# A change to a kernel

A Trainium2 kernel in raw Bass. Each change is traced through the code before it is run; then its result is given, and at the end why.

## The inputs

From the reference program:

~~~python
D_MODEL = 1024
BATCH = 1
SEQ = 512
DEPTH = 2
N_HEADS = 16
HEAD_DIM = 64
A_HEADS = 8
B_HEADS = 8
MOBA_BLOCK = 256
MOBA_TOPK = 3
MOBA_Q_CHUNK = 64
IDX_HEADS = 16
IDX_DIM = 64
DSA_TOPK_MAX = 256
DSA_Q_CHUNK = 128
DILATED_PATTERNS = ((128, 1), (512, 4), (2048, 16))
REL_BUCKETS = 32
REL_MAX_DIST = 128
D_FF = 2816
CONV_WIDTH = 3
RMS_EPS = 1e-6
DEPTH_2 = 1
CTX_LEN = 256
GRID_W = 64
BRANCH_WIDTH = 512
N_BRANCH = 3
A_KV_HEADS = 2
WINDOW = 128
B_KV_HEADS = 2
C_HEADS = 4
C_DK = 128
C_DV = 128
CHUNK = 64
BLOCK = 128
CONV_W = 3
ROPE_THETA = 10000.0
AXIS_ROPE_DIM = HEAD_DIM // 2
N_MOD = 6
EPS = 1e-6
NEG_BIG = -1e30
PROJ_SIZES = (A_HEADS * HEAD_DIM, A_KV_HEADS * HEAD_DIM, A_KV_HEADS * HEAD_DIM,
              B_HEADS * HEAD_DIM, B_KV_HEADS * HEAD_DIM, B_KV_HEADS * HEAD_DIM,
              C_HEADS * C_DK, C_HEADS * C_DK, C_HEADS * C_DK, C_HEADS * C_DV, C_HEADS * C_DV,
              N_BRANCH * D_MODEL)
PROJ_WIDTH = sum(PROJ_SIZES)
def setup_inputs(seed=0):
    out = dict(first_inputs(seed))
    for name, value in second_inputs(seed + 1).items():
        if name != "x":
            out[name + "_2"] = value
    return out
def setup_inputs(seed=0):
    import zlib
    import numpy as np
    out = dict(_drawn_inputs(seed))
    spreads = {}
    factors = {'idx_k_norm': 4.696,
     'attn_norm': 2.96,
     'final_norm': 2.809,
     'ctx_2': 4.4,
     'b_mod_2': 2.826,
     'norm_mix_2': 7.284,
     'norm_ffn_2': 9.971,
     'sink_a_2': 8.0,
     'qn_b_2': 8.0,
     'kn_b_2': 8.0,
     'gn_c_2': 8.0,
     'b_dw_2': 23.633}
    for name, (base, spread) in spreads.items():
        noise = np.random.default_rng([zlib.crc32(name.encode()), seed]).standard_normal(out[name].shape)
        drawn = base * np.exp(spread * noise) if base else spread * noise
        out[name] = jnp.asarray(drawn.astype(out[name].dtype))
    for name, factor in factors.items():
        out[name] = (out[name] * factor).astype(out[name].dtype)
    return out
~~~

## The kernel

This version passes the check below. Parts that the changes do not touch are left out, as marked.

~~~python
import math
from contextlib import ExitStack
import numpy as np
import concourse.bass as bass
from concourse import mybir
F = mybir.dt.float32
R = mybir.dt.float32r
U8 = mybir.dt.uint8
ALU = mybir.AluOpType
ACT = mybir.ActivationFunctionType
AX = mybir.AxisListType
S = 512
D = 1024
# ... lines 14 to 16 left out
CTX = 256
EPS = 1e-6
BIG = 1e30
LOW = -3e38
KEEP = 128
TOEP = 640
LEVELS = (64, 32, 16, 8, 4, 2, 1)
N_SLOT = HALF * 128
SM = {}
# ... lines 26 to 32 left out
CN = {}
# ... lines 34 to 73 left out
    def __init__(self, sem):
        self.sem, self.n, self.value, self.counting = sem, 0, {}, True
    def up(self, step, by=1):
        self.n += by
        self.value[step] = self.n
        return self.sem, by
    def at(self, step):
        return self.sem, 0 if self.counting else self.value[step]
# ... lines 82 to 88 left out
    def __init__(self, do):
        self.do, self.seen = do, {}
    def wait_ge(self, sem, value):
        if self.seen.get(id(sem), 0) < value:
            self.do.wait_ge(sem, value)
            self.seen[id(sem)] = value
def build(nc, t, out):
    ctx = ExitStack()
    with ctx:
        build_in(nc, t, out, ctx)
def build_in(nc, t, out, ctx):
    signals = []
    def signal(name):
        signals.append(Signal(ctx.enter_context(nc.semaphore(name))))
        return signals[-1]
# ... lines 104 to 106 left out
    top = [base0]
    def sb(name, shape, dt=F, at=None):
        n = int(np.prod(shape[1:])) * (1 if dt == U8 else 4)
        n = (n + 63) // 64 * 64
        if at is None:
            off = top[0]
            top[0] += n
        else:
# ... lines 115 to 122 stand in the diff
        return x.rearrange("p (i d) -> p i d", i=n)
    def in_blocks(x):
        return x.rearrange("p (i n) -> p i n", n=128)
# ... lines 126 to 139 left out
    sc1 = sb("sc1", [128, 64])
# ... lines 141 to 144 left out
    mn = sb("mn", [128, 16, 4])
    den = sb("den", [128, 16, 4])
# ... lines 147 to 151 left out
    top[0] = mark1
    tm = [sb(f"tm{i}", [128, S]) for i in range(4)]
    Sp = sb("Sp", [128, 2, S])
    Pr = sb("Pr", [128, 2, 2, S])
    PT = sb("PT", [128, 2, 4, S])
# ... lines 157 to 160 left out
    kT = sb("kT", [128, 3, S])
# ... lines 162 to 167 left out
    rl, wit = Pr, Sp[:, 0, :]
    top[0] = mark1
# ... lines 170 to 178 left out
    top[0] = mark1
    hcH = sb("hcH", [128, KD, CTX], R)
    hcL = sb("hcL", [128, KD, CTX], R)
    mixed2 = sb("mixed2", [128, 8, S])
# ... lines 183 to 213 stand in the diff
    qa = [in_blocks(sq[i][:, :]) for i in range(2)]
# ... lines 215 to 219 left out
    top[0] = mark3
# ... lines 221 to 223 left out
    top[0] = mark1
    mH, mL = sb("mH", [128, KD, S], R), sb("mL", [128, KD, S], R)
    def state(d, c):
        n_ = 4 * d + c
# ... lines 228 to 231 left out
        lo, hi = CN[name]
        return cn[:, lo + a:(hi if b is None else lo + b)]
    def M(name, a=0, b=None):
        lo, hi = SM[name]
        return sm[:, lo + a:(hi if b is None else lo + b)]
    ident = C("ident")
# ... lines 238 to 241 left out
    d_ctx, d_rope, d_band, d_dec, d_lm, d_out = (signal(f"d_{x}") for x in ("ctx", "rope", "band", "dec", "lm", "out"))
    w_hi, w_lo, gemm = signal("w_hi"), signal("w_lo"), signal("gemm")
    ev_a, ev_v = signal("ev_a"), signal("ev_v")
    eps_s, x_s, sq_s, ss_v, ss_p, tot = (signal(x) for x in ("eps_s", "x_s", "sq_s", "ss_v", "ss_p", "tot"))
    rs_ln, rs_s, hf_s, hh_s, hs_s, hl_v, hl_p = (
        signal(x) for x in ("rs_ln", "rs_s", "hf_s", "hh_s", "hs_s", "hl_v", "hl_p"))
    tab, tab_v = signal("tab"), signal("tab_v")
    ik_sq, ik_mm, ik_ln, ik_rs, ik_k, ik_t, ik_w = (
# ... lines 250 to 255 stand in the diff
    sg2, sgv = signal("sg2"), signal("sgv")
    d_c, mo_c, mo_v = several("d_c", 2), signal("mo_c"), signal("mo_v")
    bl, rr_mm, rr_v, rr_a = signal("bl"), signal("rr_mm"), signal("rr_v"), signal("rr_a")
    rp_mm, rp_u, rp_c, rp_d = (signal(x) for x in ("rp_mm", "rp_u", "rp_c", "rp_d"))
    hn_s, hn_mm, hn_ln, hn_rs, hn_x = (signal(x) for x in ("hn_s", "hn_mm", "hn_ln", "hn_rs", "hn_x"))
    t6_mm, t6_c = signal("t6_mm"), signal("t6_c")
# ... lines 262 to 268 left out
        signal(x) for x in ("y_h", "y_lv", "y_lp", "m_g", "m_v", "m_p", "m_h", "m_l", "fin_s"))
    units = weight_units()
    at = {u: n for n, u in enumerate(units)}
# ... lines 272 to 281 left out
    def sp_raw(sp, n):
        if n < len(units):
            if n >= NR:
                sp.wait_ge(*low_at(n - NR))
            sp.do.dma_start(flat_of(rawb, n), t[units[n][0]][units[n][1]]).then_inc(*d_raw[n % NR].up(n, 16))
# ... lines 287 to 292 left out
    def ve_low(ve, n):
        if n < len(units):
            ve.wait_ge(*w_hi.at(n))
            ve.do.tensor_tensor(flat_of(wLb, n), flat_of(rawb, n), flat_of(wHb, n).bitcast(F),
                                ALU.subtract).then_inc(*w_lo.up(n))
# ... lines 298 to 311 left out
        for _ in pe_steps(pe, n, parts, size(n)[0]):
# ... lines 313 to 349 left out
    def ve_norm(ve, z, n, src, gain, scale, dH, dL, ready, shift=None):
# ... lines 351 to 365 left out
    def ac_norm(ac, z, n, dH, shift=None):
# ... lines 367 to 438 left out
        def __init__(self, layer, u, name, index, kind, c, half=0):
            self.layer, self.u, self.n, self.kind, self.c, self.half = layer, u, at[name, index], kind, c, half
            self.name, self.index = name, index
            self.bank = bank[2 + u % 2]
            self.ticks = KTS[name]
# ... lines 444 to 477 left out
    def follow(a, ticks, steps, index=None, keep=None):
# ... lines 479 to 623 left out
    def pe_index(pe, n):
        i, c, W = index_item(n)
# ... lines 626 to 633 left out
        for u in range(2):
            r0 = 64 * u
            ins = pe.do.matmul(bank[4 + 2 * (n % 2) + u][:, :W], qi(c)[r0:r0 + 64, i * 128:i * 128 + 128],
                               kiT[r0:r0 + 64, :W], start=True, stop=True)
        ins.then_inc(*sc_mm.up(n))
    def ac_index(ac, n):
        W = index_item(n)[2]
# ... lines 641 to 647 stand in the diff
        ve.wait_ge(*sc_rl.at(n))
        ve.wait_ge(*ik_w.at(0))
        for u in range(2):
            h = 2 * c + u
            w_ = wiR[:, i, h:h + 1]
# ... lines 653 to 663 left out
    def ve_keep(ve):
        for i in range(1, 4):
            ve.wait_ge(*tk_s.at((i, "c")))
            for r_ in range(KEEP // 8):
# ... lines 668 to 672 left out
                yield
# ... lines 674 to 865 stand in the diff
        def end_of(self, s):
# ... lines 867 to 869 left out
    def pe_pairs(pe, a):
        for s in range(35):
            if s < 32:
                p, i = s // 4, s % 4
                W = 128 * (i + 1)
# ... lines 875 to 908 left out
    def ac_pairs(ac, a):
        for s in range(35):
            if s < 32:
# ... lines 912 to 915 left out
                for u in range(2):
                    h = 2 * p + u
                    ac.wait_ge(*at_m.at((a.key, s, u)))
                    ac.do.activation(Pr[:, s % 2, u, :W], Sp[:, u, :W], ACT.Exp, scale=-1.0, bias=mn[:, h:h + 1, i],
                                     accum_out=den[:, h:h + 1, i]).then_inc(*at_x.up((a.key, s, u)))
            yield
            if (p := a.end_of(s - 2)) is not None:
                ac.wait_ge(*at_pv.at((a.key, p)))
                ac.do.activation(in_blocks(mixH[:, p, :]), turned(bank[6 + p % 2]), ACT.Copy).then_inc(*at_fh.up((a.key, p)))
            if 1 <= s <= 32:
                q = s - 1
                i = q % 4
                ac.wait_ge(*at_t.at((a.key, q)))
# ... lines 929 to 935 stand in the diff
        for s in range(35):
            if (p := a.end_of(s - 3)) is not None:
                ve.wait_ge(*at_fh.at((a.key, p)))
                ve.do.tensor_tensor(in_blocks(mixL[:, p, :]), turned(bank[6 + p % 2]), in_blocks(mixH[:, p, :]).bitcast(F),
                                    ALU.subtract).then_inc(*at_low.up((a.key, p)))
            if s < 32:
                p, i = s // 4, s % 4
                W = 128 * (i + 1)
# ... lines 944 to 990 left out
        def bias(h, i, s, u):
            if is_masked(a, s):
                ve.wait_ge(*at_bz.at((a.key, s, u)))
                return sq[u][:, :128 * (i + 1)]
            ve.wait_ge(*d_tm[h % 4].at((a.key, h)))
            return tm[h % 4][:, 384 - 128 * i:512]
        return bias
    def po_masked(po, a):
        steps = [s for s in range(32) if is_masked(a, s)]
# ... lines 1000 to 1040 left out
        first = 24 * layer + 12 * half
# ... lines 1042 to 1060 left out
        src = bass.AP(t["cvec"].tensor, r_ * D, [[0, 128], [1, D]])
# ... lines 1062 to 1083 left out
        up, down, z = f"up{layer}", f"dn{layer}", normed[layer]
# ... lines 1085 to 1115 left out
    def ac_ffn(ac, layer, shift=None):
        up, down, z = f"up{layer}", f"dn{layer}", normed[layer]
# ... lines 1118 to 1168 left out
    def ve_ffn(ve, layer, gain, shift=None, scale=None):
        up, down, z = f"up{layer}", f"dn{layer}", normed[layer]
# ... lines 1171 to 1215 left out
        up, down, z = f"up{layer}", f"dn{layer}", normed[layer]
# ... lines 1217 to 1231 left out
        up, down = f"up{layer}", f"dn{layer}"
# ... lines 1233 to 1282 left out
        out_, jobs = [], []
# ... lines 1284 to 1333 left out
    def pe_block2(pe):
# ... lines 1335 to 1339 left out
        for x in order2:
# ... lines 1341 to 1355 left out
            elif x[1] == "v" and x[4] == 1:
                g = x[2]
                pe.wait_ge(*ev_a.at((unit2("v", g, 0), "ctx")))
# ... lines 1359 to 1365 stand in the diff
                key = rope_key(*x[1:4])
# ... lines 1367 to 1369 left out
                if x[2] == 0:
                    pe.wait_ge(*ev_a.at(unit2(*x[1:4])))
# ... lines 1372 to 1385 left out
    def pe_turn6(pe, key, src, b0, b1):
        for c in range(6):
            ins = pe.do.transpose(b128((b0, b1)[c // 3], c % 3), src[:, c * 128:c * 128 + 128], ident)
        ins.then_inc(*t6_mm.up(key))
# ... lines 1390 to 1393 left out
    def ac_block2(ac):
# ... lines 1395 to 1407 left out
        for x in order2:
            if x[0] == "ctx":
                ac_scale(ac, "ctx", CTX)
                ac_norm(ac, "ctx", CTX, tiles(hcH), shift_c)
            elif x[0] == "unit":
                ac_high(ac, unit2(*x[1:4]) + 3)
            elif x[4] == 0:
                kind, g, c = x[1:4]
# ... lines 1416 to 1423 stand in the diff
                if (u := users.index((kind, g, c))):
                    ac.wait_ge(*rp_mm.at(rope_key(*users[u - 1])))
                    ac.wait_ge(*rp_c.at(rope_key(*users[u - 1])))
                ac.do.activation(qtmp[i], bank[b], ACT.Copy,
                                 scale=(-0.125, 1.0)[g] if kind == "q" else 1.0).then_inc(*ev_a.up(n))
# ... lines 1429 to 1448 left out
    def rotated(lane):
        lane.wait_ge(*rp_mm.at(rope_key(*ropes2[-1])))
        lane.wait_ge(*rp_c.at(rope_key(*ropes2[-1])))
# ... lines 1452 to 1459 left out
        ve.do.tensor_scalar(sc1[:, 40:48], M("sink"), -1.0, None, ALU.mult).then_inc(*bl.up("sink"))
# ... lines 1461 to 1482 left out
                ve_norm(ve, "ctx", CTX, lambda k: ctxT[:, k, :], lambda k: gc[:, k:k + 1], rs[:, :CTX], tiles(hcH),
                        tiles(hcL), lambda k: ve.wait_ge(*d_ctx.at(0)), shift_c)
# ... lines 1485 to 1506 left out
    def po_block2(po):
# ... lines 1508 to 1512 left out
        for x in order2:
            if x[0] == "ctx":
                po_norm(po, "ctx", CTX, tiles(hcH), tiles(hcL), shift_c)
            elif x[0] == "part" and is_rope(x[1], x[2], x[4]):
# ... lines 1517 to 1526 left out
                po.do.tensor_tensor(dst, dst, hf[r % 2][:], ALU.add).then_inc(*rp_d.up(key))
    def sp_block2(sp):
        ffn1_done(sp)
        sp.do.dma_start(ctxT, t["ctxT"]).then_inc(*d_ctx.up(0, 16))
        sp.do.dma_start(ropes[:], t["ropes"]).then_inc(*d_rope.up(0, 16))
        sp.do.dma_start(band[:], t["band"]).then_inc(*d_band.up(0, 16))
# ... lines 1533 to 1552 stand in the diff
        return both_d[i - 1] if i else None
    def turn_after(h, d):
# ... lines 1555 to 1561 stand in the diff
                out_ += [("ticks", h + 1, 4 if d == 0 else 2), ("lf", h, d)]
                out_ += [("v6", h, d)] if d == 0 else []
                out_ += [("tail", h - 1, d)] if d == 0 and h else []
# ... lines 1565 to 1578 left out
    def g_units(h):
        return [(at["win", 16 + h], "f"), (at["win", 24 + h], "v"), (at["win", 12 + h], "q"), (at["win", 20 + h], "b"),
                (at["win", 28 + h], "s")]
    def g_unit_before(n):
        every = [x for h in range(4) for x in g_units(h)]
# ... lines 1584 to 1586 left out
        return ev_a.at(n if what in "qs" else (n, "ctx"))
    def pe_heads(pe, h):
        for n, what in g_units(h) if h < 4 else ():
            if (p := g_unit_before(n)) is not None:
                pe.wait_ge(*g_read(*p))
            if what in "qs":
                yield from pe_steps(pe, n, [h_part(pe, "mix2", bank["qs".index(what)])], 2)
            else:
                yield from pe_steps(pe, n, [h_part(pe, "mix2", bank[0]), c_part(pe, bank[1][:, :CTX])], 1)
    def ac_heads(ac, h):
        for n, what in g_units(h) if h < 4 else ():
            for k in range(4 if what in "qs" else 8):
                if k == (3 if what in "qs" else 7):
                    ac_high(ac, n + 3)
                yield
            ac.wait_ge(*gemm.at(n))
            if what in "qs":
                if what == "q" and h >= 2:
                    ac.wait_ge(*g_o.at(h - 2))
                ac.do.activation(qts[h % 2][:] if what == "q" else yc[:, h, :], bank["qs".index(what)],
                                 ACT.Silu).then_inc(*ev_a.up(n))
                continue
            if h and what == "v":
                ac.wait_ge(*t6_mm.at(("h", h - 1)))
            elif h:
                ac.wait_ge(*g_fv.at((h - 1, "fb".index(what), 1)))
# ... lines 1613 to 1638 stand in the diff
                    pe.wait_ge(*g_E.at((*p, 1, 1)))
                for c in range(6):
                    ins = pe.do.transpose(b128(4 + c // 4, c % 4), lfc[:, c * 128:c * 128 + 128], ident)
                ins.then_inc(*g_lt.up((h, d)))
# ... lines 1643 to 1699 left out
            elif what == "use":
# ... lines 1701 to 1710 left out
                for c in range(4):
                    ins = pe.do.matmul(b128(pb, c), Z[z_][:, c, :], Z[z_][:, c, :], start=True, stop=True)
                ins.then_inc(*g_pm.up((h, d, mat)))
            elif what == "out":
                pe.wait_ge(*g_cp.at((h, 1, 7)))
                for c in range(4):
                    pe.wait_ge(*g_st.at((h, 1, 4)))
                    pe.wait_ge(*g_qa.at((h, 1)))
                    pe.do.matmul(b128(2, c), vr[:, c, :], scT[:, c, :], start=True, stop=False)
# ... lines 1720 to 1732 stand in the diff
                    ac.wait_ge(*g_kd.at((*p, 1)))
                ac.do.activation(t6[:], zc[d][:], ACT.Abs).then_inc(*g_fa.up((h, d, 0)))
                ac.wait_ge(*g_fa.at((h, d, 0)))
                ac.do.activation(t6[:], t6[:], ACT.Exp, scale=-1.0).then_inc(*g_fa.up((h, d, 1)))
# ... lines 1737 to 1785 left out
    def z_free(lane, h, d, mat):
# ... lines 1787 to 1789 left out
        elif mat >= 3:
# ... lines 1791 to 1797 stand in the diff
        ve.wait_ge(*d_lm.at(0))
        ve.do.tensor_copy(lmask[0][:], lmf[:, 0:8, :]).then_inc(*bl.up("lm0"))
        ve.do.tensor_copy(lmask[1][:], lmf[:, 8:15, :]).then_inc(*bl.up("lm1"))
# ... lines 1801 to 1811 stand in the diff
                if (p := turn_before(h, d)):
                    ve.wait_ge(*g_kv.at(p))
                    ve.wait_ge(*g_fe.at((*p, 1)))
                ve.do.scalar_tensor_tensor(lfc[:], zc[d][:], 0.0, t6[:], ALU.min, ALU.subtract).then_inc(*g_fv.up((h, d, 0)))
# ... lines 1816 to 1884 left out
    def po_recurrence(po):
        g_begin(po)
        for x in order_g:
# ... lines 1888 to 1897 left out
            elif what == "make":
# ... lines 1899 to 1903 left out
                pair_mult(po, halves(Z[mat % 2], b_), halves(E4[:, :, mat % 4, :], b_),
                          halves(in_blocks(kcc[d][:, 0:S]), b_), 1 - (1, 0)[d]).then_inc(*g_w2.up((h, d, mat)))
    def sp_recurrence(sp):
        g_begin(sp)
# ... lines 1908 to 1914 stand in the diff
        lane.wait_ge(*g_tz.at(3))
# ... lines 1916 to 2012 left out
    def sp_merge(sp):
        for m, br in merge2:
            sp_raw(sp, at["win", 32 + 8 * br + m] + 6)
            sp_raw(sp, at["wbr", 8 * br + m] + 6)
# ... lines 2017 to 2025 stand in the diff
        pe_ffn(pe, 0)
        pe_second(pe)
# ... lines 2028 to 2036 stand in the diff
    def scalar_program(ac):
# ... lines 2038 to 2041 left out
# ... lines 2042 to 2051 stand in the diff
    def vector_program(ve):
# ... lines 2053 to 2055 left out
        ve_second(ve)
# ... lines 2057 to 2066 stand in the diff
        for k in range(KD):
            ve.wait_ge(*x_s.at((("dn2", 1), k)))
            ve.do.scalar_tensor_tensor(xt(k), xt(k), M("final2", k, k + 1), rs[:], ALU.mult,
                                       ALU.mult).then_inc(*fin_s.up(k))
# ... lines 2071 to 2084 left out
    def sync_program(sp):
        sp_begin(sp)
        follow(E0, sp_fill(sp, 0), sp_tiles(sp, E0))
        sp_ffn(sp, 0)
# ... lines 2089 to 2094 stand in the diff
        for k in range(KD):
# ... lines 2096 to 2119 left out
def constants():
# ... lines 2121 to 2140 left out
        up = tt_ >= mid
        mf.append(np.where(up, (s >= mid) & (s <= tt_), (s > tt_) & (s < mid)))
        mb.append(np.where(up, (s >= mid) & (s < tt_), (s >= tt_) & (s < mid)))
        same = s // (2 * b) == tt_ // (2 * b)
# ... lines 2145 to 2162 left out
    ang = np.concatenate([(tpos // 64).astype(np.float32)[:, None] * inv, (tpos % 64).astype(np.float32)[:, None] * inv], 1)
    cs = np.stack([np.cos(ang), np.sin(ang)], 0).astype(np.float32)
    cs = np.repeat(cs, 2, axis=2).transpose(2, 0, 1)
# ... lines 2166 to 2174 stand in the diff
    return np.ascontiguousarray(w.reshape(K // 128, 128, N // 128, 128).transpose(2, 1, 0, 3)).reshape(
# ... lines 2176 to 2226 left out
def kernel(**inputs):
# ... lines 2228 to 2233 left out
    t["toep"] = nc.dram_tensor("toep", (32, TOEP), F, kind="Internal").ap()
# ... lines 2235 to 2239 left out
~~~

## The check

Each version is built for the chip and then run in the instruction-level simulator with its race detector on. The run must end, and the outputs must be finite and agree with the reference within bounds. A version can fail by a data race, a semaphore race, a deadlock, NaN or inf, wrong values, a read of memory that it has not written, or a refusal by the build. The simulator fills memory that was never written with NaN and refuses most reads of bytes that still belong to an earlier tile. The race detector takes semaphore waits and drains, with what follows from them, as order. Queue order serves between TensorE's matmuls and transposes, except in the row-tile case below; on another engine it does not order a compute instruction's write after an earlier compute instruction's read, whatever the distance. It also counts as data races, when nothing orders them, two engines on one PSUM bank and 32-partition quadrant, reads included; two matmuls from different row tiles of one tiling mode into one bank and quadrant; and two Pool instructions in which different Q7 cores both read or both write the same 16 partitions, the cores being counted from each operand's start partition. A wait on an engine's compute instruction covers its earlier compute instructions. Most reads of SBUF or PSUM bytes last written under another tensor's name are refused, padding included.

## Change 1, to the kernel above

~~~diff
--- before.py
+++ after.py
@@ -115,8 +115,9 @@
             off = at
         assert off + n <= nc.sbuf_usable_end, (name, off + n)
         return nc.alloc_sbuf_tensor_at(name, list(shape), dt, offset=off)
-    ps = [ctx.enter_context(nc.psum_tensor(f"ps{i}", [128, 1024], F)) for i in range(4)]
-    bank = [ps[i // 2][:, (i % 2) * 512:(i % 2) * 512 + 512] for i in range(8)]
+    psum = ctx.enter_context(nc.psum_tensor("psum", [128, 4096], F))
+    ps = [psum[:, i * 1024:i * 1024 + 1024] for i in range(4)]
+    bank = [psum[:, i * 512:i * 512 + 512] for i in range(8)]
     def b128(b, c):
         return bank[b][:, c * 128:c * 128 + 128]
     def b3(x, n):
@@ -183,31 +184,35 @@
     yc_at = top[0]
     yc = sb("yc", [128, 4, S])
     mark3 = top[0]
-    Sp2 = [sb(f"Sq{i}", [128, 641]) for i in range(2)]
-    Pr2 = [sb(f"Pq{i}", [128, 768]) for i in range(3)]
-    PT2 = [sb("PU", [128, 6, S])]
+    zc = [sb(f"zc{i}", [128, 768]) for i in range(2)]
+    vc = sb("vc", [128, 768])
+    qts = [sb("qt0", [128, S])]
+    mark4 = top[0]
+    SP = sb("SP", [128, 2, 2, 769])
+    PU_at = top[0]
+    PU = sb("PU", [128, 12, 128])
     aqT = sb("aqT", [128, 4, S])
     bqT = sb("bqT", [128, 4, S])
-    akT, bkT = sb("akT", [128, 768], at=yc_at), sb("bkT", [128, 768])
+    akT, bkT = [sb(f"{x}kT", [128, 768], at=yc_at + 2048 + 3072 * i) for i, x in enumerate("ab")]
     avR, bvR = [[sb(f"{x}{i}", [128, 3, 128], at=tails[2 * (x == "bvR") + i]) for i in range(2)]
                 for x in ("avR", "bvR")]
-    ropes = sb("ropes", [128, 2, S], at=yc_at + 3072)
-    band = sb("band", [128, 1152])
+    ropes = sb("ropes", [128, 2, S], at=PU_at)
+    band = sb("band", [128, 640])
+    nothing = sb("nothing", [128, 768])
+    vtmp = [SP[:, 0, g, 0:768] for g in range(2)]
     ctxT = mixed2[:, :, :].rearrange("p a b -> p (a b)")[:, 0:2048].rearrange("p (k n) -> p k n", k=8)
     qtmp = [mixed2[:, 4 + i, :] for i in range(4)]
     rr = ssum
-    top[0] = mark3
+    top[0] = mark4
     decR = sb("decR", [128, 2, 1024], R)
     uR = sb("uR", [128, 2, 128], R, at=tails[0])
     lmask = [sb(f"lmask{i}", [128, 8 - i, 128], U8, at=tails[1 + i]) for i in range(2)]
-    zc = [sb(f"zc{i}", [128, 768]) for i in range(2)]
-    vc = sb("vc", [128, 768])
     t6, lfc = sb("t6", [128, 768]), sb("lfc", [128, 768])
     lfH, lfL = sb("lfH", [128, 6, 128], R), sb("lfL", [128, 6, 128], R)
     kcc = [sb(f"kcc{i}", [128, 768]) for i in range(2)]
     kd = lfc[:, :].rearrange("p (c n) -> p c n", n=128)
     vr = sb("vr", [128, 6, 128])
-    qts = [sb(f"qt{i}", [128, S]) for i in range(2)]
+    qts.append(sb("qt1", [128, S]))
     E4 = sb("E4", [128, 4, 4, 128])
     Z = [in_blocks(ssum[:, :]), in_blocks(hf[1][:, :])]
     scT = in_blocks(hf[0][:, :])
@@ -250,6 +255,7 @@
         signal(x) for x in ("ik_sq", "ik_mm", "ik_ln", "ik_rs", "ik_k", "ik_t", "ik_w"))
     sc_mm, sc_rl, sc_acc, tk_s = signal("sc_mm"), signal("sc_rl"), signal("sc_acc"), signal("tk_s")
     vt_mm, vt_c = signal("vt_mm"), signal("vt_c")
+    at_b = signal("at_b")
     at_s, at_bz, at_i, at_m, at_x, at_r, at_p, at_t, at_c, at_pv, at_fh, at_low = (
         signal("at_" + x) for x in ("s", "bz", "i", "m", "x", "r", "p", "t", "c", "pv", "fh", "low"))
     cv_a, cv_v, sg_a, sg_p, gh_s, gl_s = (signal(x) for x in ("cv_a", "cv_v", "sg_a", "sg_p", "gh_s", "gl_s"))
@@ -641,7 +647,7 @@
         ac.wait_ge(*sc_mm.at(n))
         if n >= 2:
             ac.wait_ge(*sc_acc.at((n - 2, 1)))
-        ac.do.activation(rl[:, n % 2, :, :W], ps[2 + n % 2][:, :].rearrange("p (u n) -> p u n", u=2)[:, :, :W], ACT.Relu,
+        ac.do.activation(rl[:, n % 2, :, :W], ps[2 + n % 2].rearrange("p (u n) -> p u n", u=2)[:, :, :W], ACT.Relu,
                          scale=0.125).then_inc(*sc_rl.up(n))
     def ve_index(ve, n):
         i, c, W = index_item(n)
@@ -674,192 +680,155 @@
             ve.wait_ge(*tk_s.at((i, KEEP // 8 - 1, "r")))
             ve.do.tensor_scalar(sco[i][:], sco[i][:], -2e38, BIG, ALU.is_gt, ALU.mult).then_inc(*tk_s.up(i))
             yield
-    class Plan:
-        def __init__(self, key, items, lead, Sp, Pr, PT, slots):
-            self.key, self.items, self.lead = key, items, lead
-            self.Sp, self.Pr, self.PT, self.slots = Sp, Pr, PT, slots
-            self.heads = sorted({h for h, _ in items})
-            self.ends = {q: h for h, q in {h: q for q, (h, _) in enumerate(items)}.items()}
-        def width(self, q):
-            return 128 * len(self.slots(*self.items[q]))
-    def local(i):
-        return max(i - 1, 0), min(i + 1, 3)
-    def slots2(h, i):
-        lo, hi = local(i)
-        return list(range(6)) if h >= 8 else [0, 1] + [2 + b for b in range(lo, hi + 1)]
-    W2 = Plan("W2", [(h, i) for h in range(8) for i in range(4)], 1, Sp2, Pr2, PT2, slots2)
-    G2 = Plan("G2", [(h, i) for h in range(8, 16) for i in range(4)], 0, Sp2, Pr2, PT2, slots2)
-    before = {"G2": W2}
-    def with_bias(a):
-        return a.key != "G2"
-    def scores_read(a, q):
-        return (at_m if with_bias(a) else at_x).at((a.key, q))
-    def qk_ready(pe, a, h):
-        pe.wait_ge(*rp_d.at(("q", h // 8, h % 4)))
-        pe.wait_ge(*rp_d.at(("k", h // 8)))
-        if h < 8:
-            pe.wait_ge(*ev_a.at((at["win", 4], "ctx")))
+    wide_n = 32
+    def wide_at(s):
+        return s // 16, s % 16 // 4, s % 4
+    def wide_parts(s, u):
+        g, _, i = wide_at(s)
+        if g:
+            blocks, runs = ([0, 1, 2, 3, 4, 5], [4, 2]) if u == 0 else ([4, 5, 0, 1, 2, 3], [2, 4])
         else:
-            pe.wait_ge(*hn_x.at(("kc", 1)))
-    def qk_parts(a, h, i):
-        g, h = h // 8, h % 8
-        p0 = 64 * (h // 4)
-        q = (aqT, bqT)[g][p0:p0 + 64, h % 4, i * 128:i * 128 + 128]
-        k = (akT, bkT)[g][p0:p0 + 64, :]
-        if g == 1:
-            return [(q, k[:, 0:512], 0, 512), (q, k[:, 512:768], 512, 256)]
-        lo, hi = local(i)
-        parts = [(q, k[:, 512:768], 0, 256), (q, k[:, lo * 128:lo * 128 + 256], 256, 256)]
-        if hi - lo == 2:
-            parts.append((q, k[:, hi * 128:hi * 128 + 128], 512, 128))
-        return parts
-    def v_rows(a, h, b):
-        g = h // 8
-        blk_ = b if g else (4 + b if b < 2 else b - 2)
-        return (avR, bvR)[g][blk_ // 3][:, blk_ % 3, :]
-    def v_ready(pe, a, h):
-        pe.wait_ge(*t6_c.at((h // 8, 0)))
-        pe.wait_ge(*t6_c.at((h // 8, 1)))
-    def out_free(a, h):
-        k = a.heads.index(h)
+            blocks = [b for b in (i - 1, i) if b >= 0] + [4, 5] + [b for b in (i + 1,) if b < 4]
+            runs = [len(blocks[:blocks.index(4)]), 2] + [1] * (i < 3)
+        return blocks, (1024 if u == 0 else 1920 if g == 0 and i == 0 else 1792), runs
+    def wide_width(s):
+        return 128 * len(wide_parts(s, 0)[0])
+    def wide_groups(s):
+        every = [(u, k) for u in range(2) for k in range(len(wide_parts(s, u)[0]))]
+        return [every[n:n + 4] for n in range(0, len(every), 4)]
+    wide_turns = [(s, n) for s in range(wide_n) for n in range(len(wide_groups(s)))]
+    def v_rows(g, b):
+        return (avR, bvR)[g][b // 3][:, b % 3, :]
+    def pe_wide_turn(pe, s, n):
+        k = wide_turns.index((s, n))
         if k >= 2:
-            return a, a.heads[k - 2]
-        if a.key in before:
-            b = before[a.key]
-            return b, b.heads[k - 2 + len(b.heads)]
-        return None
-    def out_read(a, h):
-        return (ev_v, ev_a)[h % 2].at((a.key, h))
-    def pe_attention(pe, a):
-        n = len(a.items)
-        for step in range(n + 4):
-            if step < n:
-                h, i = a.items[step]
-                if step >= 2:
-                    pe.wait_ge(*scores_read(a, step - 2))
-                elif a.key in before:
-                    b = before[a.key]
-                    pe.wait_ge(*scores_read(b, len(b.items) - 2 + step))
-                qk_ready(pe, a, h)
-                for lhsT, rhs, col, w_ in qk_parts(a, h, i):
-                    ins = pe.do.matmul(ps[step % 2][:, col:col + w_], lhsT, rhs, start=True, stop=True)
-                ins.then_inc(*at_s.up((a.key, step)))
-            if step >= 3 and step - 3 in a.ends:
-                h = a.ends[step - 3]
-                z, ob = h % len(a.PT), 6 + h % 2
-                if (f := out_free(a, h)) is not None:
-                    pe.wait_ge(*out_read(*f))
-                v_ready(pe, a, h)
-                cover = {}
-                for i in range(4):
-                    for b in a.slots(h, i):
-                        cover.setdefault(b, []).append(i)
-                order = sorted(cover, key=lambda b: -len(cover[b]))
-                pe.wait_ge(*at_c.at((a.key, step - 3)))
-                for b in order:
-                    lo, hi = 128 * cover[b][0], 128 * cover[b][-1] + 128
-                    ins = pe.do.matmul(bank[ob][:, lo:hi], v_rows(a, h, b), a.PT[z][:, b, lo:hi],
-                                       start=b == order[0], stop=b == order[-1])
-                ins.then_inc(*at_pv.up((a.key, h)))
-            if 2 <= step <= n + 1:
-                q = step - 2
-                T = ps[2]
-                pe.wait_ge(*at_p.at((a.key, q)))
-                if q:
-                    pe.wait_ge(*at_c.at((a.key, q - 1)))
-                elif a.key in before:
-                    b = before[a.key]
-                    pe.wait_ge(*at_c.at((b.key, len(b.items) - 1)))
-                for n_ in range(len(a.slots(*a.items[q]))):
-                    c_ = n_ * 128
-                    ins = pe.do.transpose(T[:, c_:c_ + 128], a.Pr[q % 3][:, a.lead + c_:a.lead + c_ + 128], ident)
-                ins.then_inc(*at_t.up((a.key, q)))
+            pe.wait_ge(*at_c.at(("wide", *wide_turns[k - 2])))
+        pe.wait_ge(*at_p.at(("wide", s, 1)))
+        for e, (u, x) in enumerate(wide_groups(s)[n]):
+            c_ = 1 + 128 * x
+            ins = pe.do.transpose(bank[5 + k % 2][:, e * 128:e * 128 + 128], SP[:, s % 2, u, c_:c_ + 128], ident)
+        ins.then_inc(*at_t.up(("wide", s, n)))
+    def pe_wide(pe):
+        for s in range(wide_n + 2):
+            if s < wide_n:
+                g, c, i = wide_at(s)
+                if s:
+                    pe.wait_ge(*at_m.at(("wide", s - 1, 1)))
+                pe.wait_ge(*rp_d.at(("q", g, c)))
+                pe.wait_ge(*rp_d.at(("k", g)))
+                if g:
+                    pe.wait_ge(*hn_x.at(("kc", 1)))
+                else:
+                    pe.wait_ge(*ev_a.at((at["win", 4], "ctx")))
+                done = [0, 0]
+                for r in range(len(wide_parts(s, 0)[2])):
+                    for u in range(2):
+                        blocks, at0, runs = wide_parts(s, u)
+                        w_, b, r0 = 128 * runs[r], blocks[done[u]], 64 * u
+                        o = at0 + 128 * done[u]
+                        if u == 0 and o >= 1536:
+                            pe.wait_ge(*at_b.at(("wide", s)))
+                        ins = pe.do.matmul(psum[:, o:o + w_], (aqT, bqT)[g][r0:r0 + 64, c, i * 128:i * 128 + 128],
+                                           (akT, bkT)[g][r0:r0 + 64, b * 128:b * 128 + w_], start=True, stop=True)
+                        done[u] += runs[r]
+                        if u == 1 and r == 0:
+                            ins.then_inc(*at_b.up(("wide", s)))
+                ins.then_inc(*at_s.up(("wide", s)))
+            if s >= 2:
+                q = s - 2
+                g, c, i = wide_at(q)
+                if i == 0 and q:
+                    pe.wait_ge(*at_fh.at(("wide", q // 4 - 1)))
+                pe.wait_ge(*t6_c.at((g, 0)))
+                pe.wait_ge(*t6_c.at((g, 1)))
+                pe.wait_ge(*at_c.at(("wide", q, len(wide_groups(q)) - 1)))
+                parts = [wide_parts(q, u)[0] for u in range(2)]
+                nb = len(parts[0])
+                for k in range(nb):
+                    for u in range(2):
+                        c0 = 64 * u
+                        ins = pe.do.matmul(bank[7][c0:c0 + 64, 128 * i:128 * i + 128], v_rows(g, parts[u][k])[:, c0:c0 + 64],
+                                           PU[:, u * nb + k, :], start=k == 0, stop=k == nb - 1)
+                ins.then_inc(*at_pv.up(("wide", q)))
+            if 1 <= s <= wide_n:
+                pe_wide_turn(pe, s - 1, 0)
+                pe_wide_turn(pe, s - 1, 1)
             yield
-    def runs_of(bs):
-        runs = []
-        for n_, b in enumerate(bs):
-            if runs and b == runs[-1][1] + runs[-1][2]:
-                runs[-1][2] += 1
-            else:
-                runs.append([n_, b, 1])
-        return runs
-    def ac_attention(ac, a):
-        n = len(a.items)
-        for step in range(n + 4):
-            if step >= 3 and step - 3 in a.ends:
-                ac_out(ac, a, a.ends[step - 3])
-            if 2 <= step <= n + 1:
-                q = step - 2
-                h, i = a.items[q]
-                z, T = h % len(a.PT), ps[2]
-                ac.wait_ge(*at_t.at((a.key, q)))
-                k = a.heads.index(h) - len(a.PT)
-                if k >= 0:
-                    ac.wait_ge(*at_pv.at((a.key, a.heads[k])))
-                elif a.key in before:
-                    b = before[a.key]
-                    ac.wait_ge(*at_pv.at((b.key, b.heads[k + len(b.heads)])))
-                for n_, b, w_ in runs_of(a.slots(h, i)):
-                    ins = ac.do.activation(a.PT[z][:, b:b + w_, i * 128:i * 128 + 128],
-                                           in_blocks(T[:, n_ * 128:(n_ + w_) * 128]), ACT.Copy)
-                ins.then_inc(*at_c.up((a.key, q)))
-            if step < n:
-                h, i = a.items[step]
-                W = a.width(step)
-                ac.wait_ge(*at_m.at((a.key, step)))
-                if step >= 3:
-                    ac.wait_ge(*at_t.at((a.key, step - 3)))
-                elif a.key in before:
-                    b = before[a.key]
-                    ac.wait_ge(*at_t.at((b.key, len(b.items) - 1)))
-                src = a.Sp[step % 2][:, :a.lead + W] if with_bias(a) else ps[step % 2][:, :W]
-                ac.do.activation(a.Pr[step % 3][:, :a.lead + W], src, ACT.Exp, scale=-1.0, bias=mn[:, h:h + 1, i],
-                                 accum_out=den[:, h:h + 1, i]).then_inc(*at_x.up((a.key, step)))
+            if 1 <= s <= wide_n:
+                for n in range(2, len(wide_groups(s - 1))):
+                    pe_wide_turn(pe, s - 1, n)
             yield
-    def ac_out(ac, a, h):
-        ac.wait_ge(*at_pv.at((a.key, h)))
-        if h % 2:
-            p0 = 64 * (h % 8 // 4)
-            ac.do.activation(mixed2[p0:p0 + 64, 4 * (h // 8) + h % 4, :], bank[6 + h % 2][p0:p0 + 64, :],
-                             ACT.Copy).then_inc(*ev_a.up((a.key, h)))
-    def ve_attention(ve, a, bias):
-        n = len(a.items)
-        for step in range(n + 4):
-            if step < n:
-                h, i = a.items[step]
-                W, j = a.width(step), step % 2
-                mcol = mn[:, h:h + 1, i]
-                ve.wait_ge(*at_s.at((a.key, step)))
-                if not with_bias(a):
-                    ve.do.tensor_reduce(mcol, ps[j][:, :W], AX.X, ALU.min).then_inc(*at_m.up((a.key, step)))
+    def ac_wide_turn(ac, s, n):
+        k = wide_turns.index((s, n))
+        w_ = len(wide_groups(s)[n])
+        ac.wait_ge(*at_t.at(("wide", s, n)))
+        if s:
+            ac.wait_ge(*at_pv.at(("wide", s - 1)))
+        ac.do.activation(PU[:, 4 * n:4 * n + w_, :], bank[5 + k % 2][:, :128 * w_].rearrange("p (e n) -> p e n", n=128),
+                         ACT.Copy).then_inc(*at_c.up(("wide", s, n)))
+    def ac_wide(ac):
+        for s in range(wide_n + 2):
+            if s < wide_n:
+                g, c, i = wide_at(s)
+                lo, hi = g, 1 + wide_width(s)
+                for u in range(2):
+                    h = 8 * g + 2 * c + u
+                    ac.wait_ge(*at_m.at(("wide", s, u)))
+                    ac.do.activation(SP[:, s % 2, u, lo:hi], SP[:, s % 2, u, lo:hi], ACT.Exp, scale=-1.0,
+                                     bias=mn[:, h:h + 1, i], accum_out=den[:, h:h + 1, i]).then_inc(*at_x.up(("wide", s, u)))
+            if 1 <= s <= wide_n:
+                if s == 1:
+                    rotated(ac)
+                ac_wide_turn(ac, s - 1, 0)
+                ac_wide_turn(ac, s - 1, 1)
+            yield
+            if 1 <= s <= wide_n:
+                for n in range(2, len(wide_groups(s - 1))):
+                    ac_wide_turn(ac, s - 1, n)
+            if s >= 2 and (s - 2) % 4 == 3:
+                q = s - 2
+                g, c, _ = wide_at(q)
+                ac.wait_ge(*at_pv.at(("wide", q)))
+                ac.do.activation(mixed2[:, 4 * g + c, :], bank[7], ACT.Copy).then_inc(*at_fh.up(("wide", q // 4)))
+            yield
+    def ve_wide(ve):
+        for s in range(wide_n + 2):
+            if s < wide_n:
+                g, c, i = wide_at(s)
+                W = wide_width(s)
+                ve.wait_ge(*at_s.at(("wide", s)))
+                ve.wait_ge(*d_band.at(0))
+                if s >= 2:
+                    ve.wait_ge(*at_t.at(("wide", s - 2, len(wide_groups(s - 2)) - 1)))
                 else:
-                    if step >= 2:
-                        ve.wait_ge(*at_x.at((a.key, step - 2)))
-                    elif a.key in before:
-                        b = before[a.key]
-                        ve.wait_ge(*at_x.at((b.key, len(b.items) - 2 + step)))
-                    first = BIG
-                    if a.lead:
-                        first = sc1[:, 40 + h:41 + h]
-                        ve.do.tensor_copy(a.Sp[j][:, 0:1], first).then_inc(*at_i.up((a.key, step)))
-                    ve.do.tensor_tensor_reduce(a.Sp[j][:, a.lead:a.lead + W], ps[j][:, :W], bias(h, i, step), 1.0,
-                                               first, ALU.add, ALU.min, mcol).then_inc(*at_m.up((a.key, step)))
-            if step >= 3 and step - 3 in a.ends:
-                h = a.ends[step - 3]
-                if h % 2 == 0:
-                    p0 = 64 * (h % 8 // 4)
-                    ve.wait_ge(*at_pv.at((a.key, h)))
-                    ve.do.tensor_copy(mixed2[p0:p0 + 64, 4 * (h // 8) + h % 4, :],
-                                      bank[6 + h % 2][p0:p0 + 64, :]).then_inc(*ev_v.up((a.key, h)))
-            if 1 <= step <= n:
-                h, i = a.items[step - 1]
-                p_ = a.Pr[(step - 1) % 3][:, a.lead:a.lead + a.width(step - 1)]
-                dcol = den[:, h:h + 1, i]
-                ve.wait_ge(*at_x.at((a.key, step - 1)))
-                ve.do.reciprocal(dcol, dcol).then_inc(*at_r.up((a.key, step - 1)))
-                ve.wait_ge(*at_r.at((a.key, step - 1)))
-                ve.do.tensor_scalar(p_, p_, dcol, None, ALU.mult).then_inc(*at_p.up((a.key, step - 1)))
+                    ve.wait_ge(*t6_mm.at(1))
+                for u in range(2):
+                    h = 8 * g + 2 * c + u
+                    sink = sc1[:, 40 + c + 4 * u:41 + c + 4 * u]
+                    if g == 0:
+                        ve.do.tensor_copy(SP[:, s % 2, u, 0:1], sink).then_inc(*at_i.up(("wide", s, u)))
+                    bias = nothing[:, 0:W] if g else band[:, 128:640] if i == 0 else band[:, 0:W]
+                    o = wide_parts(s, u)[1]
+                    ve.do.tensor_tensor_reduce(SP[:, s % 2, u, 1:1 + W], psum[:, o:o + W], bias, 1.0, BIG if g else sink,
+                                               ALU.add, ALU.min, mn[:, h:h + 1, i]).then_inc(*at_m.up(("wide", s, u)))
             yield
+            if s < wide_n:
+                g, c, i = wide_at(s)
+                W = wide_width(s)
+                h = 8 * g + 2 * c
+                ve.wait_ge(*at_x.at(("wide", s, 0)))
+                ve.wait_ge(*at_x.at(("wide", s, 1)))
+                dcol = den[:, h:h + 2, i]
+                ve.do.reciprocal(dcol, dcol).then_inc(*at_r.up(("wide", s)))
+                ve.wait_ge(*at_r.at(("wide", s)))
+                for u in range(2):
+                    p_ = SP[:, s % 2, u, 1:1 + W]
+                    ve.do.tensor_scalar(p_, p_, den[:, h + u:h + u + 1, i], None, ALU.mult).then_inc(*at_p.up(("wide", s, u)))
+            yield
+    def beside(steps, more):
+        for n, _ in enumerate(steps):
+            if n % 2 == 0 and 2 <= n < 66:
+                more()
     class Pairs:
         def __init__(self, key, layer):
             self.key, self.layer, self.n = key, layer, 32
@@ -929,7 +898,7 @@
                 if i == 0 and q:
                     ac.wait_ge(*at_pv.at((a.key, q // 4 - 1)))
                 ac.do.activation(PT[:, :, 0:i + 1, i * 128:i * 128 + 128],
-                                 ps[2][:, :].rearrange("p (u b n) -> p u b n", u=2, b=4)[:, :, 0:i + 1, :],
+                                 ps[2].rearrange("p (u b n) -> p u b n", u=2, b=4)[:, :, 0:i + 1, :],
                                  ACT.Copy).then_inc(*at_c.up((a.key, q)))
             yield
     def ve_pairs(ve, a, bias):
@@ -1359,7 +1328,7 @@
                 for y in (4, 5):
                     if y in read:
                         pe.wait_ge(*read[y])
-                pe_turn6(pe, g, Pr2[g], 4, 5)
+                pe_turn6(pe, g, vtmp[g], 4, 5)
                 read[4], read[5] = t6_c.at((g, 0)), t6_c.at((g, 1))
             elif is_rope(x[1], x[2], x[4]):
                 r, src, _ = rope_of(*x[1:4])
@@ -1416,8 +1385,8 @@
                 n, (b, b1) = unit2(kind, g, c), banks2(kind, c)
                 ac.wait_ge(*gemm.at(n))
                 if kind == "v":
-                    ac.do.activation(Pr2[g][:, 0:S], bank[b], ACT.Copy).then_inc(*ev_a.up(n))
-                    ac.do.activation(Pr2[g][:, S:768], bank[b1][:, :CTX], ACT.Copy).then_inc(*ev_a.up((n, "ctx")))
+                    ac.do.activation(vtmp[g][:, 0:S], bank[b], ACT.Copy).then_inc(*ev_a.up(n))
+                    ac.do.activation(vtmp[g][:, S:768], bank[b1][:, :CTX], ACT.Copy).then_inc(*ev_a.up((n, "ctx")))
                     continue
                 i = g if kind == "k" else c
                 users = [y for y in ropes2 if (y[1] if y[0] == "k" else y[2]) == i]
@@ -1533,20 +1502,10 @@
         for x in order2:
             if x[0] == "unit":
                 sp_raw(sp, unit2(*x[1:4]) + 6)
-    def ve_banded(ve):
-        def bias(h, i, step):
-            lo, hi = local(i)
-            n_ = 256 + 128 * (hi - lo + 1)
-            ve.wait_ge(*d_band.at(0))
-            return band[:, 640:640 + n_] if i == 0 else band[:, 0:n_]
-        return bias
     def g_begin(lane):
-        lane.wait_ge(*at_pv.at(("G2", 15)))
-        lane.wait_ge(*ev_a.at(("G2", 15)))
-        lane.wait_ge(*ev_v.at(("G2", 14)))
-        lane.wait_ge(*at_x.at(("G2", 31)))
-        lane.wait_ge(*at_p.at(("G2", 31)))
-        lane.wait_ge(*at_c.at(("G2", 31)))
+        lane.wait_ge(*at_pv.at(("wide", wide_n - 1)))
+        lane.wait_ge(*at_fh.at(("wide", wide_n // 4 - 1)))
+        lane.wait_ge(*at_p.at(("wide", wide_n - 1, 1)))
     both_d = [(h, d) for h in range(4) for d in range(2)]
     def turn_before(h, d):
         i = both_d.index((h, d))
@@ -1555,7 +1514,7 @@
         i = both_d.index((h, d))
         return both_d[i + 1] if i < 7 else None
     def g_order():
-        out_ = [("ticks", 0, 9), ("fa", 0, 0), ("ticks", 0, 8), ("fb", 0, 0), ("ticks", 0, 99)]
+        out_ = [("ticks", 0, 99), ("fa", 0, 0), ("fb", 0, 0)]
         for h in range(4):
             for d in range(2):
                 nxt = turn_after(h, d)
@@ -1613,26 +1572,25 @@
             dst = {"f": zc[0], "b": zc[1], "v": vc}[what]
             ac.do.activation(dst[:, 0:S], bank[0], ACT.Copy).then_inc(*ev_a.up(n))
             ac.do.activation(dst[:, S:768], bank[1][:, :CTX], ACT.Copy).then_inc(*ev_a.up((n, "ctx")))
-    def quiet_heads(h, step):
+    def ve_heads(ve, h):
         for n, what in g_units(h) if h < 4 else ():
             for k in range(4 if what in "qs" else 8):
                 if k == (3 if what in "qs" else 7):
-                    step(n)
+                    ve_low(ve, n + 3)
                 yield
-    def ticks(gens, make, h, n):
+    def ticks(gens, make, lane, h, n):
         if h not in gens:
-            gens[h] = make(h)
+            gens[h] = make(lane, h)
         for _ in range(n):
             next(gens[h], None)
     def z_done(lane, h, d):
         lane.wait_ge(*ev_a.at((at["win", (16, 20)[d] + h], "ctx")))
-    def pe_recurrence(pe):
+    def pe_recurrence(pe, gens):
         g_begin(pe)
-        gens = {}
         for x in order_g:
             what, h, d = x[0], x[1], x[2] if len(x) > 2 else None
             if what == "ticks":
-                ticks(gens, lambda h_: pe_heads(pe, h_), h, d)
+                ticks(gens, pe_heads, pe, h, d)
             elif what == "lf":
                 pe.wait_ge(*g_fv.at((h, d, 0)))
                 if (p := turn_before(h, d)):
@@ -1720,13 +1678,12 @@
                     pe.do.matmul(b128(2, c), state(0, c), qa[0][:, c, :], start=False, stop=False)
                     ins = pe.do.matmul(b128(2, c), state(1, c), qa[1][:, c, :], start=False, stop=True)
                 ins.then_inc(*g_o.up(h))
-    def ac_recurrence(ac):
+    def ac_recurrence(ac, gens):
         g_begin(ac)
-        gens = {}
         for x in order_g:
             what, h, d = x[0], x[1], x[2] if len(x) > 2 else None
             if what == "ticks":
-                ticks(gens, lambda h_: ac_heads(ac, h_), h, d)
+                ticks(gens, ac_heads, ac, h, d)
             elif what == "fa":
                 z_done(ac, h, d)
                 if (p := turn_before(h, d)):
@@ -1791,7 +1748,7 @@
             lane.wait_ge(*g_pm.at((h, d, mat - 2)))
         elif p:
             lane.wait_ge(*g_pm.at((*p, 7 if mat == 1 else 6)))
-    def ve_recurrence(ve):
+    def ve_recurrence(ve, gens):
         g_begin(ve)
         ve.wait_ge(*d_dec.at(0))
         ve.do.tensor_copy(decR[:, :, :].rearrange("p a b -> p (a b)"), e4f).then_inc(*bl.up("dec"))
@@ -1801,11 +1758,11 @@
         ve.do.tensor_copy(uR[:, 0, :], C("uf")).then_inc(*bl.up("u0"))
         ve.do.tensor_copy(uR[:, 1, :], C("ub")).then_inc(*bl.up("u1"))
         ve.wait_ge(*bl.at("lm1"))
-        gens, scored = {}, None
+        scored = None
         for x in order_g:
             what, h, d = x[0], x[1], x[2] if len(x) > 2 else None
             if what == "ticks":
-                ticks(gens, lambda h_: quiet_heads(h_, lambda n: ve_low(ve, n + 3)), h, d)
+                ticks(gens, ve_heads, ve, h, d)
             elif what == "fb":
                 ve.wait_ge(*g_fa.at((h, d, 2)))
                 z_done(ve, h, d)
@@ -1908,7 +1865,7 @@
         sp.do.dma_start(e4f, t["decay"].rearrange("p a b -> p (a b)")).then_inc(*d_dec.up(0, 16))
         sp.wait_ge(*bl.at("dec"))
         sp.do.dma_start(lmf, t["lmask"]).then_inc(*d_lm.up(0, 16))
-        for h in range(4):
+        for h in range(1, 4):
             for n, _ in g_units(h):
                 sp_raw(sp, n + 6)
     def g_end(lane):
@@ -2017,9 +1974,6 @@
         sp_units(sp, "wout", 0, 8)
     def shift_f(k):
         return modT[:, 24 + k, 0:1]
-    def alone(steps):
-        for _ in steps:
-            pass
     def tensor_program(pe):
         pe_begin(pe)
         follow(E0, pe_fill(pe, 0), pe_pairs(pe, E0), lambda n: pe_index(pe, n))
@@ -2028,9 +1982,9 @@
         follow(C1, pe_fill(pe, 1), pe_pairs(pe, C1))
         pe_ffn(pe, 1)
         pe_block2(pe)
-        alone(pe_attention(pe, W2))
-        alone(pe_attention(pe, G2))
-        pe_recurrence(pe)
+        gens = {}
+        beside(pe_wide(pe), lambda: ticks(gens, pe_heads, pe, 0, 1))
+        pe_recurrence(pe, gens)
         pe_merge(pe)
         pe_ffn(pe, 2)
         pe_total(pe, "final", S)
@@ -2042,10 +1996,9 @@
         follow(C1, ac_fill(ac, 1), ac_pairs(ac, C1))
         ac_ffn(ac, 1)
         ac_block2(ac)
-        alone(ac_attention(ac, W2))
-        rotated(ac)
-        alone(ac_attention(ac, G2))
-        ac_recurrence(ac)
+        gens = {}
+        beside(ac_wide(ac), lambda: ticks(gens, ac_heads, ac, 0, 1))
+        ac_recurrence(ac, gens)
         ac_merge(ac)
         ac_ffn(ac, 2, shift_f)
         ac_scale(ac, "final", S)
@@ -2057,10 +2010,11 @@
         follow(C1, ve_fill(ve, 1), ve_pairs(ve, C1, ve_toeplitz(ve, C1)))
         ve_ffn(ve, 1, gain_of("ffn1"))
         ve_block2(ve)
-        alone(ve_attention(ve, W2, ve_banded(ve)))
-        rotated(ve)
-        alone(ve_attention(ve, G2, None))
-        ve_recurrence(ve)
+        ve.do.memset(nothing[:], 0.0).then_inc(*bl.up("nothing"))
+        ve.wait_ge(*bl.at("nothing"))
+        gens = {}
+        beside(ve_wide(ve), lambda: ticks(gens, ve_heads, ve, 0, 1))
+        ve_recurrence(ve, gens)
         ve_merge(ve)
         ve_ffn(ve, 2, lambda k: gf[:, k:k + 1], shift_f, lambda m: modT[:, 40 + m, 0:1])
         ve.wait_ge(*rs_s.at("final"))
@@ -2089,6 +2043,8 @@
         follow(C1, sp_fill(sp, 1), sp_tiles(sp, C1))
         sp_ffn(sp, 1)
         sp_block2(sp)
+        for n, _ in g_units(0):
+            sp_raw(sp, n + 6)
         sp_recurrence(sp)
         sp_merge(sp)
         sp_ffn(sp, 2)
@@ -2166,9 +2122,9 @@
     cs = np.concatenate([cs, cs], 0)
     j = np.arange(384)
     near = np.where(np.abs(j[None, :] - 128 - i[:, None]) <= 128, 0.0, BIG)
-    band = np.zeros((128, 1152), np.float32)
-    band[:, 256:640] = near
-    band[:, 896:] = near[:, 128:]
+    band = np.zeros((128, 640), np.float32)
+    band[:, 0:256] = near[:, 0:256]
+    band[:, 512:640] = near[:, 256:384]
     return {"consts": c, "decay": np.stack([np.concatenate(mf, 1), np.concatenate(mb, 1)], 1).astype(np.float32), "lmask": msk, "onehot": oh, "maskrow": mr, "ropes": np.ascontiguousarray(cs), "band": band}
 def pack(w, kt=None):
     K, N = w.shape
~~~

### Trace

1. Hunks in order.
- PSUM becomes one tensor `psum` [128, 4096]; `ps` and `bank` become slices of it.
- The layout moves `zc`, `vc` and `qt0` to `mark3`. `SP`, `PU`, `aqT`, `bqT`, `band` and `nothing` follow `mark4`, `akT`/`bkT` sit inside `yc`, `ropes` lies on `PU`, and `vtmp` is a view of `SP`.
- A new signal `at_b` appears, and `ps[2]`-style indexing drops `[:, :]`.
- `Plan` and the three `*_attention` functions are replaced by `pe_wide`, `ac_wide`, `ve_wide` and `beside`.
- The v units land in `vtmp`.
- `ve_banded` goes, and `g_begin` waits on "wide" keys.
- `g_order` starts with all ticks of head 0. `quiet_heads` becomes `ve_heads`, and `gens` is passed in.
- The weight DMAs of head 0 move before `sp_recurrence`.
- The programs call `beside`, and `band` shrinks to 640 columns.

2. Score columns, by hand.
- s=0 (g=0, i=0): blocks [0,4,5,1], runs [1,2,1]. u=0 fills 1024–1536 (bank 2). u=1 fills 1920–2048 (bank 3), then 2048–2304 and 2304–2432 (bank 4).
- s=1: blocks [0,1,4,5,2], runs [2,2,1]. u=0 takes 1024–1280, 1280–1536 and 1536–1664. u=1 takes 1792–2048, 2048–2304 and 2304–2432.
- s=3: four blocks, runs [2,2].
- s=16 to 31: u=0 runs [4,2] take 1024–1536 and 1536–1792. u=1 runs [2,4] take 1792–2048 and 2048–2560.
No matmul crosses a 512-column bank edge, and no columns overlap.

3. Do the two row tiles (partitions 0–63 and 64–127) collide in bank 3? The Trainium skill's PSUM page says two unordered TensorE writes from different row tiles of one tiling mode into one bank and quadrant collide. Only u=1 run 0 and u=0's last run share bank 3. `if u == 0 and o >= 1536: pe.wait_ge(*at_b.at(("wide", s)))` holds the second until the first completes, and that increment was issued at r=0, so there is no self-deadlock. The next step waits `at_m` of (s-1, 1), which follows the whole previous step. Closed.

4. Values. Old heads read rows `64 * (h // 4)`, chunk `h % 4`. The new pair (c, u) is head c+4u, and the sink is `40 + c + 4 * u`, so they match. The output row `4 * g + c` holds u=0 on partitions 0–63 and u=1 on 64–127, as before. Context keys are columns 512–768, blocks 4 and 5; old `v_rows` sent slots 0 and 1 there too. The mask order (i-1, i, ctx, ctx, i+1) meets `band` as near[0:256], 256 zeros, near[256:384]. i=0 takes 128:640 (512 wide) and i=3 takes 0:512. For g=1, u=1 the order [4,5,0,1,2,3] is the one used for both k and v. `PU[:, u * nb + k, :]` matches the u-major groups of four.

5. Group counts. s=0 has 8 entries, 2 groups; s=1 has 10, in groups of 4, 4 and 2; g=1 has 12, in 3 groups. `pe_wide_turn` uses n=0 and 1 always, so both exist. Bank 5+k%2 is reused after `at_c` of turn k-2.

6. Bank 7. Each i starts with `start=k == 0`, which clears bits over the bank on the quadrants written. Earlier i columns have finished accumulating and their data stay. u=0 and u=1 are on different quadrants, both with K=128. ACT reads at s=5 after `at_pv` of 3; PE's q=4 at step 6 waits `at_fh` of 0. Ordered.

7. SP slots. At s, VE writes `SP[:, s % 2]` after `at_t` of the last group of s-2. That transpose followed `at_p`, so ACT's and VE's accesses of s-2 are behind it. At s=0 the bytes hold `vtmp`; `t6_mm.at(1)` covers the PE reads. Column 0 is written only for g=0, and g=1 starts its Exp at `lo = g` = 1, so nothing unwritten is read. Slot width 769 holds 1+768.

8. PU on `ropes`. ACT first writes PU at s=1, after `rotated(ac)`, which waits the last `rp_mm` and `rp_c`, and after `at_m` of steps 0 and 1, which follow VE's block work. Whichever of these engines reads the table is thus covered. `ropes` is 4096 bytes inside PU's 6144 and stops short of `aqT`. At s the PU write waits `at_pv` of s-1.

9. Progress over a middle trip, s=9. PE scores 9 need `at_m(8,1)`; PV 7 needs `at_c(7, last)`, from ACT step 8. Turns (8,0) and (8,1) need `at_p(8,1)`, from VE step 8. ACT's Exp 9 needs VE's first half of 9, which needs `at_t(7, last)`, issued by PE at step 8. ACT turn (8,0) needs `at_pv(7)`, already issued by PE. No cycle.

10. Ticks of head 0. Units take 8+8+4+8+4 = 32 ticks, and even n from 2 to 64 gives 32; each generator yields twice per s on all three lanes. Tick 9 is at s=9: ACT waits `gemm` of f, issued by PE at or before its tick 9, and PE's v unit waits ACT's read, which follows ACT's turns of 8. VE's `ve_low` waits `w_hi` at a tick that ACT reaches after Exp(s), for which VE has already issued `at_m`. SP's raw DMAs wait lows that do not depend on `g_begin`. The last unit's Silu falls to the `("ticks", 0, 99)` trip.

11. Banks 0 and 1 for head 0 have no bank wait on the first unit. PE's first tick is at s=1 after `at_p(0,1)`, which follows VE's block work and, through `at_x`, ACT's. All earlier readers are behind it.

12. Bank 4 at s=0: is any block read still open? Inside `pe_wide`, PE has waited only `rp_d` of q 0,0 and k 0 and the context copy. The old version wrote banks 0 to 3 under the same waits, but bank 4 only after `at_p`. `pe_turn6(pe, g, vtmp[g], 4, 5)` writes bank 4 and its reads carry `t6_c`, which `pe_wide` waits for only at s=2. Whether `rp_d` of q 0,0 follows those reads depends on `order2` and the rope lines, which are left out. This stays open; no printed line shows a conflict.

13. Buffers written early. `zc`, `vc` and `qt0` lie between `mark3` and `mark4`, apart from everything wide uses. `yc[:, 0, :]` is the first 2048 bytes; `akT` starts at +2048 and `bkT` ends at +8192. Rows 1 to 3 of `yc` are written only after `g_begin`.

14. `g_begin`. `at_pv(31)` covers PE's reads of PU, v, q and k; `at_p(31,1)` covers VE's reads of `band` and `nothing` and ACT's Exp; `at_fh(7)` covers bank 7. `decR` and the rest may then overlay.

15. Space from `mark3`: 11264 + 12352 + 6144 + 16384 + 2560 + 3072 = 51776 bytes, against 50816 before in the attention layout and at least 51200 in the recurrence layout. Growth is small. Operands are legal: `tensor_tensor_reduce` has one PSUM input, and `nothing` is memset and waited for before use.

16. Weighing. Row tiles, slots, masks, head mapping and ticks close on printed lines. The riskiest new access is the s=0 score write into bank 4, whose protection would come through unseen order; a data race there is the likeliest failure. Bank 3 sharing closes with the `at_b` wait. The forecast is a pass.

Verdict before the run: it passes the check (chance of passing: 72 in 100).

### Result

The version passed the check. It also gave the right result on a Trainium2 chip.

## Why change 1 passed

A near version failed with a data race:

~~~text
PsumBankConflict: PSUM bank conflict (core 0): PE WRITE(psum) and the earlier PE WRITE(psum) both use PSUM bank 3, partitions 0-31, and nothing orders them: the earlier instruction is PE instruction #6078 and engine PE is only synchronized with PE instructions through #6076. PSUM collision: two Tensor Engine matmuls from different row tiles (stationary operands at SBUF partitions 64 and 0, tiling mode 64x128) write the same PSUM bank quadrant (partitions 0-127 and 0-127) without ordering. The PE array runs different row tiles of one tiling mode concurrently; on trn2 this is NRT error 1004 (PSUM_COLLISION) at 4 or more fp32 columns per matmul and silently wrong sums at 1-2 columns.
[cut]
~~~

From that version to this one:

~~~diff
--- before.py
+++ after.py
@@ -256,4 +256,5 @@
     sc_mm, sc_rl, sc_acc, tk_s = signal("sc_mm"), signal("sc_rl"), signal("sc_acc"), signal("tk_s")
     vt_mm, vt_c = signal("vt_mm"), signal("vt_c")
+    at_b = signal("at_b")
     at_s, at_bz, at_i, at_m, at_x, at_r, at_p, at_t, at_c, at_pv, at_fh, at_low = (
         signal("at_" + x) for x in ("s", "bz", "i", "m", "x", "r", "p", "t", "c", "pv", "fh", "low"))
@@ -726,7 +727,11 @@
                         w_, b, r0 = 128 * runs[r], blocks[done[u]], 64 * u
                         o = at0 + 128 * done[u]
+                        if u == 0 and o >= 1536:
+                            pe.wait_ge(*at_b.at(("wide", s)))
                         ins = pe.do.matmul(psum[:, o:o + w_], (aqT, bqT)[g][r0:r0 + 64, c, i * 128:i * 128 + 128],
                                            (akT, bkT)[g][r0:r0 + 64, b * 128:b * 128 + w_], start=True, stop=True)
                         done[u] += runs[r]
+                        if u == 1 and r == 0:
+                            ins.then_inc(*at_b.up(("wide", s)))
                 ins.then_inc(*at_s.up(("wide", s)))
             if s >= 2:
~~~

Bank 3 was the easiest place to break. From s=1 on, where a query block has five key blocks or g is 1, u=1 run 0 fills columns 1792–2048 and the last u=0 run starts at 1536; both lie in bank 3. Their stationary operands are `aqT`/`bqT` rows at `r0 = 64 * u`, so they are different row tiles.

The deciding rule, stated by the message and by the Trainium skill's PSUM page, is that queue order does not separate different row tiles of one tiling mode within one bank and quadrant.

`if u == 0 and o >= 1536:` makes PE wait on `at_b`, raised by u=1's matmul at `r == 0`, and so orders the pair. The near version lacks only these `at_b` lines. Its message names bank 3, stationary partitions 64 and 0, and PE known complete only through #6076 while #6078 was earlier. The instructions are likely s=1's run 0 of u=1 (#6078) and its u=0 run at 1536; the message does not name the step. `pe.wait_ge(*at_m.at(("wide", s - 1, 1)))` separates one step from the next.

The trace in hindsight. The forecast was right. Step 3 decided it, with step 2's columns: bank 3 is the only bank both row tiles use, and `at_b` orders them. Recounted, 32 ticks, 51776 bytes against 50816 and at least 51200, and the columns all hold. Step 12 rested on left-out lines and stayed open over bank 4 at s=0; the pass settles it for the checker, and the correct chip result agrees, though the closing line is not printed. Step 16 ranked that doubt as the riskiest access, while the near version's run shows bank 3 was where a missing line fails.

To carry over. When two 64-row matmul streams of one tiling mode at stationary partitions 0 and 64 are packed into adjacent PSUM columns, list the banks of each run and require a completion wait or an explicit drain, not queue order, wherever both row tiles reach one bank and quadrant.
